# A change to a kernel

A Trainium2 kernel in Tile. Each change is traced through the code before it is run; then its result is given, and at the end why.

## The inputs

From the reference program:

~~~python
D_MODEL = 1024
BATCH = 1
SEQ = 1024
DEPTH = 1
CHUNK = 64
HEAD_DIM = 64
MIX_WIDTH = D_MODEL
A_HEADS = (MIX_WIDTH // 2) // HEAD_DIM
A_KV_HEADS = 2
A_GROUP = A_HEADS // A_KV_HEADS
A_WINDOW = 128
A_BAND_CHUNKS = -(-A_WINDOW // CHUNK) + 1
B_HEADS = (MIX_WIDTH - A_HEADS * HEAD_DIM) // HEAD_DIM
B_LEFT_CHUNKS = 8
B_BAND_CHUNKS = B_LEFT_CHUNKS + 1
B_MAX_REL = 128
D_FF = 4 * D_MODEL
EPS = 1e-6
NEG_INF = -1e30
QA_W = A_HEADS * HEAD_DIM
KA_W = A_KV_HEADS * HEAD_DIM
QB_W = B_HEADS * HEAD_DIM
PROJ_W = QA_W + 2 * KA_W + 3 * QB_W
kernel_name = "hybrid_swa_sink_chunk_relpos_block"
_drawn_inputs = setup_inputs
def setup_inputs(seed: int = 0) -> dict:
    key = jax.random.key(seed)
    ks = jax.random.split(key, 13)
    f32 = jnp.float32
    def nrm(k, shape, scale):
        return jax.random.normal(k, shape, f32) * scale
    return {
        "x": nrm(ks[0], (BATCH, SEQ, D_MODEL), 1.0),
        "norm1_g": 1.0 + nrm(ks[1], (DEPTH, D_MODEL), 0.02),
        "w_in": nrm(ks[2], (DEPTH, D_MODEL, PROJ_W), D_MODEL ** -0.5),
        "sinks_a": nrm(ks[3], (DEPTH, A_HEADS), 0.5),
        "rel_bias_b": nrm(ks[4], (DEPTH, B_HEADS, 2 * B_MAX_REL + 1), 0.1),
        "out_norm_a_g": 1.0 + nrm(ks[5], (DEPTH, QA_W), 0.02),
        "out_norm_b_g": 1.0 + nrm(ks[6], (DEPTH, QB_W), 0.02),
        "w_out": nrm(ks[7], (DEPTH, MIX_WIDTH, D_MODEL), MIX_WIDTH ** -0.5),
        "norm2_g": 1.0 + nrm(ks[8], (DEPTH, D_MODEL), 0.02),
        "w_ff1": nrm(ks[9], (DEPTH, D_MODEL, D_FF), D_MODEL ** -0.5),
        "w_ff2": nrm(ks[10], (DEPTH, D_FF, D_MODEL), D_FF ** -0.5),
        "final_norm_g": 1.0 + nrm(ks[11], (D_MODEL,), 0.02),
    }
def setup_inputs(seed=0):
    import zlib
    import numpy as np
    out = dict(_drawn_inputs(seed))
    spreads = {}
    factors = {'out_norm_a_g': 5.267, 'out_norm_b_g': 5.081, 'norm2_g': 3.961, 'final_norm_g': 2.823}
    for name, (base, spread) in spreads.items():
        noise = np.random.default_rng([zlib.crc32(name.encode()), seed]).standard_normal(out[name].shape)
        drawn = base * np.exp(spread * noise) if base else spread * noise
        out[name] = __import__('jax').numpy.asarray(drawn.astype(out[name].dtype))
    for name, factor in factors.items():
        out[name] = (out[name] * factor).astype(out[name].dtype)
    return out
~~~

## The kernel

This version passes the check below. Parts that the changes do not touch are left out, as marked.

~~~python
from contextlib import ExitStack
import concourse.bass as bass
import concourse.tile as tile
from concourse import mybir
from concourse._compat import with_exitstack
from concourse.masks import make_identity
F32 = mybir.dt.float32
F32R = mybir.dt.float32r
AF = mybir.ActivationFunctionType
ALU = mybir.AluOpType
PSUM = bass.MemoryType.PSUM
DRAM = bass.MemoryType.DRAM
P = 128
SEQ = 1024
D = 1024
NK = D // P
TB = SEQ // P
HALF = 512
DFF = 4096
NF = DFF // P
HD = 64
EPS = 1e-6
NEG = -1e30
BIG = 3e38
QA0, KA0, VA0, QB0, KB0, VB0 = 0, 512, 640, 768, 1280, 1792
NPAGES = 35
# ... lines 27 to 34 stand in the diff
    ctx: ExitStack,
    tc: tile.TileContext,
    x: bass.AP,
    xT: bass.AP,
    norm1_g: bass.AP,
    w_in: bass.AP,
    sinks: bass.AP,
    relb: bass.AP,
    dist: bass.AP,
# ... lines 44 to 50 left out
):
    nc = tc.nc
    cp = ctx.enter_context(tc.tile_pool(name="cp", bufs=1))
    main = ctx.enter_context(tc.tile_pool(name="main", bufs=1))
    small = ctx.enter_context(tc.tile_pool(name="small", bufs=4))
    dp = ctx.enter_context(tc.tile_pool(name="dp", bufs=1, space=DRAM))
    def f(ap):
        return ap.bitcast(F32)
    def page(shape, name, dt=F32R):
        return main.tile(shape, dt, tag="pg", bufs=NPAGES, name=name)
    def stage(shape, name):
        return main.tile(shape, F32, tag="ws", bufs=3, name=name)
    ident = cp.tile([P, P], F32, name="ident")
    make_identity(nc, ident)
    ones = cp.tile([P, 1], F32, name="ones")
    nc.vector.memset(ones, 1.0)
    eps4 = cp.tile([P, 1], F32, name="eps4")
    nc.vector.memset(eps4, EPS / 4)
    nsink = cp.tile([P, 8], F32, name="nsink")
    psink = cp.tile([P, 8], F32, name="psink")
    ogc = cp.tile([P, 8], F32, name="ogc")
    g1c = cp.tile([P, 8], F32, name="g1c")
# ... lines 73 to 78 stand in the diff
            if pe_order["last"] is not None:
                dep = mybir.DependencyInfo(mybir.DependencyClass.NoSync, mybir.DependencyReason.DATA)
                tc.add_manual_dep(ins.ins, pe_order["last"], dep, reason="program order")
            pe_order["last"] = ins.ins.name
    def matmul(*args, **kw):
        pe(nc.tensor.matmul(*args, **kw))
    def transpose(*args):
        pe(nc.tensor.transpose(*args))
    def split_l(engine, lo, full, hi):
        engine.tensor_tensor(lo, full, f(hi), ALU.subtract)
    def rstd(ss, n, width, name, r=None):
        if r is None:
            r = small.tile([P, width], F32, tag=f"rs{width}", name=f"r_{name}")
        u = small.tile([P, width], F32, tag=f"ru{width}", name=f"u_{name}")
        w = small.tile([P, width], F32, tag=f"rw{width}", name=f"w_{name}")
        q = small.tile([P, width], F32, tag=f"rq{width}", name=f"q_{name}")
        nc.scalar.activation(u, ss, AF.Sqrt, bias=eps4, scale=1.0 / (4 * n))
        nc.vector.tensor_scalar(w, ss, 1.0 / (4 * n), EPS / 4, ALU.mult, ALU.add)
        nc.vector.reciprocal(q, u)
        nc.vector.tensor_tensor(w, w, q, ALU.mult)
        nc.vector.tensor_tensor(w, w, u, ALU.add)
        nc.vector.reciprocal(r, w)
        return r
    def mm3(ps, a, b, start, stop):
# ... lines 103 to 119 stand in the diff
    sp_ = ExitStack()
    sp = sp_.enter_context(tc.tile_pool(name="sp", bufs=1))
    sps = sp_.enter_context(tc.tile_pool(name="sps", bufs=1, space=PSUM))
    r1 = cp.tile([P, TB], F32, name="r1")
# ... lines 124 to 147 stand in the diff
        nc.scalar.activation(R1[:, t * HALF : (t + 1) * HALF], tp, AF.Copy)
    def project(acc, w, t, ks=range(NK)):
# ... lines 150 to 161 stand in the diff
            nc.vector.tensor_tensor(f(st[:, 1]), acc, R1[:, c], ALU.mult)
        nc.scalar.activation(st[:, 0], f(st[:, 1]), AF.Copy)
        if kind[0] == "q":
            split_l(low_engine, st[:, 1], f(st[:, 1]), st[:, 0])
            for s in range(2):
                flip = s if kind == "q" else int(kind[1])
                for hl in range(2):
                    half = hl ^ flip
                    nc.sync.dma_start(f(dst[s][half * HD : (half + 1) * HD, c]), f(st[s * HD : (s + 1) * HD, hl]))
        else:
            split_l(low_engine, dst[2][:, c], f(st[:, 1]), st[:, 0])
            for s in range(2):
                for rep in range(2):
                    nc.sync.dma_start(f(dst[s][rep * HD : (rep + 1) * HD, c]), f(st[s * HD : (s + 1) * HD, 0]))
    def turn_v(st, name, dst, t, psum, tag, bufs):
        tp = psum.tile([P, 4, 2, HD], F32, tag=tag, bufs=bufs, name=f"vt_{name}_{t}")
        for b in range(4):
            transpose(tp[:, b].rearrange("p a c -> p (a c)"), f(st[:, 0, b * P : (b + 1) * P]), ident)
# ... lines 180 to 210 stand in the diff
    dbase = at.tile([P, 2 * P], F32, name="dbase")
    padF = [at.tile([P, 2, 2 * P], F32R, name=f"padF{i}") for i in range(1)]
    padL = [at.tile([P, 2, 2 * P], F32R, name=f"padL{i}") for i in range(2)]
    for T in padF:
        nc.gpsimd.memset(f(T[:, :, P:]), 0.0)
# ... lines 216 to 238 stand in the diff
    def scores(kind, i, Q, K, flip, S):
        k0, n = window(kind, i)
        if n > 512:
            parts = [(S[:, 0, :320], 0, 320), (S[:, 1, :320], 320, 320)]
        else:
            w = max(n, 2 * P)
            parts = [(S[:, 0, :w], 0, w)]
        low = slice(flip * HD, (flip + 1) * HD)
        for hl in range(2):
            rows = low if hl else slice(0, P)
            for dst, o, w in parts:
# ... lines 250 to 264 left out
    def stats(name):
        return [small.tile([P, 4], F32, tag=t, name=f"{t}_{name}") for t in ("nm", "sm", "rc")]
    def split_transposed(tp, T, lo, hi):
        nc.scalar.activation(T[:, 0, lo:hi], tp, AF.Copy)
        split_l(nc.vector, T[:, 1, lo:hi], tp, T[:, 0, lo:hi])
    sq = {}
    class Pair:
        def __init__(self, kind, j, Q, K, V, y=None):
            self.kind, self.j, self.Q, self.K, self.V, self.y = kind, j, Q, K, V, y
            self.m = j if kind == "A" else 4 + j
            self.bias, self.out = [], {}
        def biases(self):
            if self.bias:
                return self.bias
            for s in range(2):
                h = 2 * self.j + s
                b = at.tile([P, 5 * P], F32, tag="bias", bufs=2, name=f"b_{self.kind}{h}")
                if self.kind == "A":
                    nc.gpsimd.tensor_scalar(b[:, : 2 * P], dbase, 2.0 ** -(h + 1), None, ALU.mult)
                else:
                    nc.sync.dma_start(b, relb[h])
                    nc.gpsimd.memset(b[:HD, 5 * P - HD :], NEG)
                    nc.gpsimd.memset(b[HD:, :HD], NEG)
                self.bias.append(b)
            return self.bias
        def rows(self, t):
            if t not in self.out:
                self.out[t] = (
                    at.tile([P, HALF], F32, tag="Y", bufs=2, name=f"Y{self.m}_{t}"),
                    at.tile([P, HALF], F32, tag="yc", bufs=1, name=f"yc{self.m}_{t}"),
                )
            return self.out[t]
        def finish(self, t):
            Y, yc = self.out[t]
            c = slice(t * HALF, (t + 1) * HALF)
            if self.j == 0 and t == 0:
                sq[self.kind] = page([P, SEQ], f"sq{self.kind}", F32)
# ... lines 302 to 307 stand in the diff
            if self.y is None:
                nc.sync.dma_start(yd[self.m, :, c], Y)
            else:
                split_y(self.y, c, Y, self.m)
    class UnitA:
        def __init__(self, pair, i0):
            self.pair, self.i0, self.name = pair, i0, f"A{pair.j}_{i0}"
            self.first = [lambda s=s: self.score(s) for s in range(2)]
            self.second = [lambda: self.turn(0), lambda: self.turn(1), lambda: self.apply(0), lambda: self.apply(1)]
            self.P = {}
            self.T = {}
            self.banks = [[x for x in ((i0 - 1, (0,)), (i0 + 1, (1,))) if x[0] >= 0], [(i0, (0, 1))]]
        def score(self, s):
            p, j = self.pair, self.pair.j
# ... lines 322 to 328 stand in the diff
            for b in range(2):
                c = slice(2 * s + b, 2 * s + b + 1)
                self.P[b, s] = exponentials(
                    "A", self.i0 + b, p.biases()[s], nsink[:, h : h + 1],
                    self.S[:, s, b : b + 1], pt[:, b * 2 * P : (b + 1) * 2 * P], self.nm[:, c], self.sm[:, c],
                )
            if s == 0:
                return
            es = small.tile([P, 2, 2], F32, tag="es", name=f"es_{self.name}")
            sink = psink[:, 2 * j : 2 * j + 2].unsqueeze(2).to_broadcast([P, 2, 2])
            nc.vector.tensor_tensor(es, self.nm.rearrange("p (a b) -> p a b", a=2), sink, ALU.add)
            nc.scalar.activation(es, es, AF.Exp)
            nc.vector.tensor_tensor(self.sm, self.sm, es.rearrange("p a b -> p (a b)"), ALU.add)
            nc.vector.reciprocal(self.rc, self.sm)
            for (b, s), (k0, n, q) in self.P.items():
                engine = nc.gpsimd if (b, s) in POOL_NORM else nc.vector
# ... lines 345 to 351 stand in the diff
                    for s in range(2):
                        k0, _, q = self.P[b, s]
                        transpose(tp[:, col : col + P], q[:, (kb - k0) * P : (kb - k0 + 1) * P], ident)
                        col += P
            split_transposed(tp[:, :col], T, 0, col)
        def apply(self, u):
            p = self.pair
            if u == 0:
                self.av = aps.tile([P, 2, 2, P], F32, tag="av", bufs=1, name=f"av_{self.name}")
            av = self.av.rearrange("p a b c -> p (a b c)")
            col = 0
            for n, (kb, qs) in enumerate(self.banks[u]):
                w = 2 * P * len(qs)
                for hl in range(2):
                    matmul(
                        av[:, qs[0] * 2 * P : qs[0] * 2 * P + w], p.V[kb // 4][:, kb % 4, p.j // 2],
                        self.T[u][:, hl, col : col + w],
                        start=u == 0 and n == 0 and hl == 0, stop=u == 1 and hl == 1, skip_group_check=True,
                    )
                col += w
            if u == 0:
                return
            ym, yc = p.rows(self.i0 // 4)
            c = slice(self.i0 % 4 * P, (self.i0 % 4 + 2) * P)
            v = lambda a: a.rearrange("p (a b) -> p a b", a=2)
            for s in range(2):
                row = slice(s * HD, (s + 1) * HD)
                nc.scalar.activation(v(yc[row, c]), self.av[HD:, :, s, :], AF.Copy)
                nc.vector.tensor_tensor(v(ym[row, c]), self.av[:HD, :, s, :], v(yc[row, c]), ALU.add)
            if self.i0 % 4 == 2:
                p.finish(self.i0 // 4)
    class UnitB:
        def __init__(self, pair, s, t):
            self.pair, self.s, self.t, self.h = pair, s, t, 2 * pair.j + s
            self.i0, self.name = 4 * t, f"B{self.h}_{t}"
            self.kbs = list(range(max(0, self.i0 - 4), self.i0 + 4))
            self.first = [lambda b=b: self.score(b) for b in range(4)]
            self.second = [lambda n=n: self.step(n) for n in range(len(self.kbs) + 1)]
            self.P = {}
            self.T = {}
        def score(self, b):
            p, h = self.pair, self.h
            if b == 0:
# ... lines 395 to 401 stand in the diff
            )
            nc.vector.reciprocal(self.rc[:, c], self.sm[:, c])
            nc.vector.tensor_scalar(q[:, :n], q[:, :n], self.rc[:, c], None, ALU.mult)
        def step(self, n):
            if n < len(self.kbs):
                self.turn(self.kbs[n])
            if n > 0:
                self.apply(self.kbs[n - 1])
        def span(self, kb):
            return range(max(kb, self.i0), min(kb + 4, self.i0 + 3) + 1)
        def turn(self, kb):
            qs = self.span(kb)
            w = len(qs) * P
            tp = aps.tile([P, HALF], F32, tag="w", bufs=3, name=f"pt_{self.name}_{kb}")
            for n, i in enumerate(qs):
                k0, _, q = self.P[i]
                transpose(tp[:, n * P : (n + 1) * P], q[:, (kb - k0) * P : (kb - k0 + 1) * P], ident)
            c0 = (qs[0] - self.i0) * P
            if w == P:
                front = c0 == 0
                pads = padF if front else padL
                T = pads[pad_count[front] % len(pads)]
                pad_count[front] += 1
                lo = 0 if front else P
                c0 -= lo
# ... lines 427 to 433 stand in the diff
            p = self.pair
            first, last = kb == self.kbs[0], kb == self.kbs[-1]
            if first:
                self.av = aps.tile([P, HALF], F32, tag="av", bufs=1, name=f"av_{self.name}")
            T, c0, w = self.T[kb]
            for hl in range(2):
                matmul(
                    self.av[:, c0 : c0 + w], p.V[kb // 4][:, kb % 4, self.s], T[:, hl, :w],
                    start=first and hl == 0, stop=last and hl == 1, skip_group_check=True,
                )
            if not last:
                return
            ym, yc = p.rows(self.t)
            row = slice(self.s * HD, (self.s + 1) * HD)
# ... lines 448 to 454 stand in the diff
        nc.scalar.activation(y[0][:, c], src, AF.Copy, scale=gain)
        nc.vector.scalar_tensor_tensor(y[1][:, c], src, gain, f(y[0][:, c]), ALU.mult, ALU.subtract)
    def group_rstd(kind, psum, tag, bufs, r):
        ps = psum.tile([P, TB], F32, tag=tag, bufs=bufs, name=f"ss_{kind}")
        for tb in range(TB):
            matmul(ps[:, tb : tb + 1], sq[kind][:, tb * P : (tb + 1) * P], ones, start=True, stop=True)
        return rstd(ps, HALF, TB, f"g{kind}", r)
    nc.scalar.dma_start(dbase, dist)
    nc.scalar.dma_start(ogc, og)
    nc.scalar.dma_start(psink, sinks.partition_broadcast(P))
    nc.vector.tensor_scalar(nsink, psink, -1.0, None, ALU.mult)
    def load_y(m):
        st = stage([P, SEQ], f"sty{m}")
        nc.sync.dma_start(st, yd[m])
        y = [page([P, SEQ], f"y{hl}_{m}") for hl in range(2)]
        split_y(y, slice(0, SEQ), st, m)
        return y
    def out_weight(m):
        return load_weight(w_out[m * P : (m + 1) * P, :], [P, D], f"o{m}", pool)
    hres = []
    def out_proj(ys, ws, rr, tb, dh, psum, tag, bufs, name):
        c = slice(dh * HALF, (dh + 1) * HALF)
        h = hres[tb][:, c]
        ps = psum.tile([P, HALF], F32, tag=tag, bufs=bufs, name=f"op_{name}_{tb}_{dh}")
        for q, (y, w) in enumerate(zip(ys, ws)):
            mm3(
                ps, [v[:, tb * P : (tb + 1) * P] for v in y], [v[:, c] for v in w],
                q == 0, q == 3,
            )
            if q == 3:
                nc.vector.scalar_tensor_tensor(h, ps, rr[:, tb : tb + 1], h, ALU.mult, ALU.add)
            yield
    class Filler:
# ... lines 488 to 495 stand in the diff
                    next(item[1])
                    item[2] = True
        def step(self):
            while self.queue:
                self.ready(2)
                try:
                    next(self.queue[0][1])
                    return
                except StopIteration:
                    self.queue.pop(0)
        def steps(self, n):
            self.due += n
            while self.due >= 1:
                self.due -= 1
                self.step()
# ... lines 511 to 516 left out
        for r, work in enumerate(unit.second):
# ... lines 518 to 522 left out
    def out_proj_a():
        ys, ws = [], []
        for m in range(4):
            ys.append(load_y(m))
            ws.append(out_weight(m))
        yield
        for tb in range(TB):
            hres.append(page([P, D], f"h{tb}", F32))
            nc.sync.dma_start(hres[tb], x[tb * P : (tb + 1) * P, :])
            for dh in range(2):
# ... lines 533 to 552 stand in the diff
        while len(ahead) < n and todo:
            unit, name, _ = todo.pop(0)
# ... lines 555 to 565 stand in the diff
        ahead.remove(unit)
        interleave(unit, list(look_ahead(LOOK_AHEAD if unit.name[0] == "A" else 1)), n_fill)
    fill.finish("out")
    rB = small.tile([P, TB], F32, tag="rB", bufs=1, name="rB")
    ap_.close()
    mp = ctx.enter_context(tc.tile_pool(name="mp", bufs=1, reuse_waits="tile"))
    mps = ctx.enter_context(tc.tile_pool(name="mps", bufs=1, space=PSUM, reuse_waits="tile"))
    def page2(shape, name):
        return mp.tile(shape, F32R, tag="pg2", bufs=8, name=name)
    g2b = mp.tile([P, D], F32, tag="gb", name="g2b")
    nc.sync.dma_start(g2b, norm2_g.partition_broadcast(P))
    r2 = cp.tile([P, TB], F32, name="r2")
    n2T = []
    def norm2(tb):
        h = hres[tb]
        tmp = main.tile([P, D], F32, tag="tst", bufs=2, name=f"n2_{tb}")
        nc.vector.tensor_tensor(tmp, h, g2b, ALU.mult)
        t, c = tb // 4, slice((tb % 4) * P, (tb % 4 + 1) * P)
        if tb % 4 == 0:
            new = page if t == 0 else page2
            n2T.append([[new([P, 2, HALF], f"n2T{t}{hl}{g}") for g in range(4)] for hl in range(2)])
        for g in range(2):
            tp = mps.tile([P, 4, P], F32, tag="f2", bufs=2, name=f"tp_{tb}_{g}")
            for k in range(4):
                transpose(tp[:, k, :], tmp[:, (4 * g + k) * P : (4 * g + k + 1) * P], ident)
            for q in range(2):
                hi, lo = (n2T[t][hl][2 * g + q][:, :, c] for hl in range(2))
                nc.scalar.activation(hi, tp[:, 2 * q : 2 * q + 2], AF.Copy)
                split_l(nc.vector, lo, tp[:, 2 * q : 2 * q + 2], hi)
        ss = small.tile([P, 1], F32, tag="ss", name=f"ss2_{tb}")
        junk = main.tile([P, D], F32, tag="tst", bufs=2, name=f"jk_{tb}")
        nc.scalar.activation(junk, h, AF.Square, accum_out=ss)
        nc.vector.tensor_scalar(ss, ss, 1.0 / D, EPS, ALU.mult, ALU.add)
        nc.vector.reciprocal(r2[:, tb : tb + 1], ss)
    ys, ws = [], []
    for m in range(4, 8):
        ys.append(load_y(m) if m < 7 else y7)
        ws.append(out_weight(m))
    def out_proj_b(tb):
        return [out_proj(ys, ws, rB, tb, dh, mps, "mm", 4, "B") for dh in range(2)]
    def run(steps, n=4):
        for _ in range(n):
            next(steps)
    head = out_proj_b(0) + out_proj_b(1)[:1]
# ... lines 610 to 618 stand in the diff
        for steps in out_proj_b(tb):
            run(steps)
# ... lines 621 to 627 stand in the diff
        ps = mps.tile([P, HALF], F32, tag="mm", bufs=4, name=f"f1_{fi}_{t}")
        for k in range(NK):
            n = [n2T[t][hl][k // 2][:, k % 2, :] for hl in range(2)]
            mm3(ps, (w[0][:, k], w[1][:, k]), n, k == 0, k == NK - 1)
        c = slice(t * HALF, (t + 1) * HALF)
        rl = mp.tile([P, HALF], F32, tag="rl", bufs=3, name=f"rl_{fi}_{t}")
        nc.scalar.activation(rl, ps, AF.Relu)
        nc.vector.scalar_tensor_tensor(rl, ps, 0.0, rl, ALU.max, ALU.mult)
        nc.scalar.activation(u[0][:, c], rl, AF.Copy)
        split_l(nc.vector, u[1][:, c], rl, u[0][:, c])
# ... lines 638 to 671 stand in the diff
    for g in groups:
        if pending is None:
            w1s = [w1(fi) for fi in g]
            us = [hidden(fi) for fi in g]
            for t in range(2):
                for n, fi in enumerate(g):
                    ff1(fi, t, w1s[n], us[n])
                    if (t, n) == (0, 0):
                        norm2(TB - 1)
        else:
            us = []
            for fi in g:
                w, u = w1(fi), hidden(fi)
                for t in range(2):
                    ff1(fi, t, w, u)
# ... lines 687 to 698 stand in the diff
def _lay_out(inputs):
    import numpy as np
    a = {n: np.ascontiguousarray(v) for n, v in inputs.items()}
    rel = a["rel_bias_b"][0]
    far = np.repeat(rel[:, 256:], 512, axis=1)
    ext = np.concatenate([far, rel[:, 255:0:-1]], axis=1)
    band = np.stack([ext[:, 127 - p : 127 - p + 640] for p in range(128)], axis=1)
    d = -np.abs(128 + np.arange(128)[:, None] - np.arange(256)[None, :]).astype(np.float32)
# ... lines 707 to 715 left out
def build(arrays):
    import concourse.bacc as _bacc
    nc = _bacc.Bacc("TRN2", target_bir_lowering=False, num_devices=1)
    args = [nc.dram_tensor(f"in_{n}_dram", arrays[n].shape, F32, kind="ExternalInput").ap() for n in _INS]
    args.append(nc.dram_tensor("out_0_dram", (SEQ, D), F32, kind="ExternalOutput").ap())
# ... lines 721 to 729 left out
~~~

## The check

Each version is built for the chip and then run in the instruction-level simulator with its race detector on. The run must end, and the outputs must be finite and agree with the reference within bounds. A version can fail by a data race, a semaphore race, a deadlock, NaN or inf, wrong values, a read of memory that it has not written, or a refusal by the build. The simulator fills memory that was never written with NaN and refuses most reads of bytes that still belong to an earlier tile. Tile gives a tile its slot at its first write; tiles of one tag take their slots in the order in which the code first writes them, while other ready work may be reordered; a deadlock over slots is found when the kernel is built. The race detector takes semaphore waits and drains, with what follows from them, as order. Queue order serves between TensorE's matmuls and transposes, except in the row-tile case below; on another engine it does not order a compute instruction's write after an earlier compute instruction's read, whatever the distance. It also counts as data races, when nothing orders them, two engines on one PSUM bank and 32-partition quadrant, reads included; two matmuls from different row tiles of one tiling mode into one bank and quadrant; and two Pool instructions in which different Q7 cores both read or both write the same 16 partitions, the cores being counted from each operand's start partition. A wait on an engine's compute instruction covers its earlier compute instructions. Most reads of SBUF or PSUM bytes last written under another tensor's name are refused, padding included.

## Change 1, to the kernel above

~~~diff
--- before.py
+++ after.py
@@ -27,8 +27,9 @@
 FG = 2
 LOOK_AHEAD = 2
 START_FILL = 3
-A_FILL = 6
-B_FILL = (8, 16)
+A_FILL = 7
+B_FILL = (10, 15)
+LAST_FILL = ((9, 9), (13, 12))
 POOL_NORM = ((1, 0), (1, 1))
 @with_exitstack
 def kernel_body(
@@ -73,6 +74,14 @@
     nc.scalar.dma_start(g1c, norm1_g)
     warm = cp.tile([P, 1], F32, name="warm")
     nc.scalar.activation(warm, eps4, AF.Sqrt)
+    last_load = [None]
+    def load(dst, src, mark=False):
+        ins = nc.sync.dma_start(dst, src)
+        if last_load[0] is not None:
+            dep = mybir.DependencyInfo(mybir.DependencyClass.NoSync, mybir.DependencyReason.DATA)
+            tc.add_manual_dep(ins.ins, last_load[0], dep, reason="program order")
+        if mark:
+            last_load[0] = ins.ins.name
     pe_order = {"on": False, "last": None}
     def pe(ins):
         if pe_order["on"]:
@@ -103,17 +112,22 @@
         matmul(ps, a[0], b[0], start=start, stop=False)
         matmul(ps, a[0], b[1], start=False, stop=False)
         matmul(ps, a[1], b[0], start=False, stop=stop)
-    def load_weight(src, shape, name, low_engine, parts=1, between=()):
+    def load_weight(src, shape, name, low_engine, cuts=1, pieces=1):
         st = stage(shape, f"st_{name}")
         w = [page(shape, f"w{hl}_{name}") for hl in range(2)]
-        n = shape[1] // parts
-        for i in range(parts):
-            c = slice(i * n, (i + 1) * n)
-            nc.sync.dma_start(st[:, c], src[:, c])
-            nc.scalar.activation(w[0][:, c], st[:, c], AF.Copy)
-            split_l(low_engine, w[1][:, c], st[:, c], w[0][:, c])
-            if i < len(between):
-                between[i]()
+        def steps():
+            n = shape[1] // cuts
+            for i in range(0, shape[1], n):
+                load(st[:, i : i + n], src[:, i : i + n])
+                for j in range(i, i + n, n // pieces):
+                    c = slice(j, j + n // pieces)
+                    nc.scalar.activation(w[0][:, c], st[:, c], AF.Copy)
+                    split_l(low_engine, w[1][:, c], st[:, c], w[0][:, c])
+                yield
+        if cuts > 1:
+            return w, steps()
+        for _ in steps():
+            pass
         return w
     yd = dp.tile([8, P, SEQ], F32, name="yd")
     ap_ = ExitStack()
@@ -124,24 +138,25 @@
     R1 = page([P, SEQ], "R1", F32)
     xT_src = xT.rearrange("(k p) s -> p k s", p=P)
     nT = [[[page([P, 2, HALF], f"nT{t}{hl}{g}") for g in range(4)] for hl in range(2)] for t in range(2)]
-    def load_xT(t, g):
-        xs = sp.tile([P, 2, HALF], F32, tag="xs", bufs=6, name=f"xs{t}{g}")
-        for k in range(2):
-            nc.sync.dma_start(xs[:, k], xT_src[:, 2 * g + k, t * HALF : (t + 1) * HALF])
-        for k in range(2):
-            gain = g1c[:, 2 * g + k : 2 * g + k + 1]
-            hi = nT[t][0][g][:, k]
-            nc.scalar.activation(hi, xs[:, k], AF.Copy, scale=gain)
-            nc.vector.scalar_tensor_tensor(nT[t][1][g][:, k], xs[:, k], gain, f(hi), ALU.mult, ALU.subtract)
+    xs = {}
+    def load_xT(t, k):
+        if k % 2 == 0:
+            xs[t] = sp.tile([P, 2, HALF], F32, tag="xs", bufs=6, name=f"xs{t}{k // 2}")
+        src = xs[t][:, k % 2]
+        nc.sync.dma_start(src, xT_src[:, k, t * HALF : (t + 1) * HALF])
+        gain = g1c[:, k : k + 1]
+        hi, lo = (nT[t][hl][k // 2][:, k % 2] for hl in range(2))
+        nc.scalar.activation(hi, src, AF.Copy, scale=gain)
+        nc.vector.scalar_tensor_tensor(lo, src, gain, f(hi), ALU.mult, ALU.subtract)
     def token_scales(t):
         ss = small.tile([P, 4], F32, tag="ss4", name=f"ss1_{t}")
         for b in range(4):
             tb = 4 * t + b
-            xs = sp.tile([P, D], F32, tag="xr", bufs=4, name=f"xr{tb}")
-            nc.sync.dma_start(xs, x[tb * P : (tb + 1) * P, :])
-            nc.scalar.activation(xs, xs, AF.Square, accum_out=ss[:, b : b + 1])
-        c = slice(4 * t, 4 * t + 4)
-        rstd(ss, D, 4, f"n1_{t}", r1[:, c])
+            xr = sp.tile([P, D], F32, tag="xr", bufs=4, name=f"xr{tb}")
+            load(xr, x[tb * P : (tb + 1) * P, :], True)
+            nc.scalar.activation(xr, xr, AF.Square, accum_out=ss[:, b : b + 1])
+        rstd(ss, D, 4, f"n1_{t}", r1[:, 4 * t : 4 * t + 4])
+    def scales_along(t):
         tp = sps.tile([P, HALF], F32, tag="r", bufs=2, name=f"r1_{t}")
         for b in range(4):
             transpose(tp[:, b * P : (b + 1) * P], r1[:, 4 * t + b : 4 * t + b + 1].to_broadcast([P, P]), ident)
@@ -150,12 +165,15 @@
         for k in ks:
             n = [nT[t][hl][k // 2][:, k % 2, :] for hl in range(2)]
             mm3(acc, (w[0][:, k], w[1][:, k]), n, k == 0, k == NK - 1)
-    def place(acc, kind, name, dst, t, psum, tag, bufs, low_engine):
-        st = main.tile([P, 2, HALF], F32R, tag="tst", bufs=2, name=f"ts_{name}_{t}")
+    def place(acc, kind, name, dst, t, low_engine):
+        if name == "vA":
+            st = page([P, 2, HALF], f"ts_{name}_{t}")
+        else:
+            st = main.tile([P, 2, HALF], F32R, tag="tst", bufs=2, name=f"ts_{name}_{t}")
         c = slice(t * HALF, (t + 1) * HALF)
         if kind == "v":
             nc.vector.tensor_tensor(f(st[:, 0]), acc, R1[:, c], ALU.mult)
-            return lambda: turn_v(st, name, dst, t, psum, tag, bufs)
+            return lambda *where: turn_v(st, name, dst, t, *where)
         if kind[0] == "q":
             nc.vector.scalar_tensor_tensor(f(st[:, 1]), acc, HD**-0.5, R1[:, c], ALU.mult, ALU.mult)
         else:
@@ -180,31 +198,75 @@
         hi = dst[t][:, :, :, :HD]
         nc.scalar.activation(hi, tp, AF.Copy)
         split_l(nc.vector, dst[t][:, :, :, HD:], tp, hi)
-    def proj_weight(c0, name, low_engine, *parts):
-        return load_weight(w_in[:, c0 : c0 + P].rearrange("(k p) c -> p k c", p=P), [P, NK, P], name, low_engine, *parts)
+    def proj_weight(c0, name, low_engine, *cuts):
+        return load_weight(w_in[:, c0 : c0 + P].rearrange("(k p) c -> p k c", p=P), [P, NK, P], name, low_engine, *cuts)
     def new_q(name):
         return [page([P, SEQ], f"Q{name}{s}") for s in range(2)]
     def new_k(name):
         return [page([P, SEQ], f"K{name}{s}") for s in range(3)]
     def new_v(name):
         return [page([P, 4, 2, 2 * HD], f"V{name}{t}") for t in range(2)]
+    def in_proj(c0, kind, name, dst, new):
+        w = proj_weight(c0, name, nc.gpsimd)
+        yield
+        later = None
+        for t in range(2):
+            acc = aps.tile([P, HALF], F32, tag="w", bufs=3, name=f"ip_{name}_{t}")
+            for k in range(NK):
+                project(acc, w, t, (k,))
+                if k == 2 and later:
+                    later(aps, "w", 3)
+                if k == NK - 1:
+                    if t == 0:
+                        dst.extend(new(name))
+                    later = place(acc, kind, name, dst, t, nc.gpsimd)
+                yield
+        if later:
+            yield
+            yield
+            later(aps, "w", 3)
     dve, pool = nc.vector, nc.gpsimd
     KA, VA, Q = new_k("A"), new_v("A"), new_q("A0")
     first = [("k", KA0, "kA", KA), ("q0", QA0, "qA0", Q), ("v", VA0, "vA", VA)]
-    wts = [proj_weight(KA0, "kA", dve, 2, (lambda: load_xT(0, 0), lambda: load_xT(0, 1)))]
-    wts.append(proj_weight(QA0, "qA0", pool, 2, (lambda: load_xT(0, 2), lambda: load_xT(0, 3))))
-    wts.append(proj_weight(VA0, "vA", pool))
-    for g in range(4):
-        load_xT(1, g)
+    def load_steps(plan):
+        for work in plan:
+            if isinstance(work, int):
+                load_xT(0, work)
+            else:
+                next(work)
+    pe_order["on"] = True
+    wk, k_steps = proj_weight(KA0, "kA", dve, 4)
+    wq, q_steps = proj_weight(QA0, "qA0", pool, 2)
+    load_steps([0, k_steps, 1, k_steps, 2, 3, k_steps, q_steps, 4, 5, k_steps, 6, q_steps, 7])
+    wts = [wk, wq, proj_weight(VA0, "vA", pool)]
     token_scales(0)
+    for k in range(NK):
+        load_xT(1, k)
     token_scales(1)
-    for t in range(2):
-        for (kind, c0, name, dst), w in zip(first, wts):
-            acc = sps.tile([P, HALF], F32, tag="ip", bufs=6, name=f"ip_{name}_{t}")
-            project(acc, w, t)
-            later = place(acc, kind, name, dst, t, sps, "r", 2, nc.vector)
-            if later:
-                later()
+    def first_acc(n, t):
+        return sps.tile([P, HALF], F32, tag="ip", bufs=6, name=f"ip_{first[n][2]}_{t}")
+    def first_place(n, t, acc):
+        kind, _, name, dst = first[n]
+        return place(acc, kind, name, dst, t, nc.vector)
+    accs = [first_acc(n, 0) for n in range(3)]
+    for n, ks in ((0, range(6)), (1, range(4)), (0, (6, 7)), (1, range(4, 8)), (2, range(8))):
+        project(accs[n], wts[n], 0, ks)
+    scales_along(0)
+    turns = [first_place(n, 0, accs[n]) for n in range(3)]
+    accs = [first_acc(n, 1) for n in range(3)]
+    project(accs[0], wts[0], 1)
+    project(accs[1], wts[1], 1)
+    Qs = [Q, [], [], []]
+    ahead_A1 = in_proj(QA0 + P, "q0", "qA1", Qs[1], new_q)
+    next(ahead_A1)
+    project(accs[2], wts[2], 1, (0, 1))
+    turns[2](sps, "r", 2)
+    project(accs[2], wts[2], 1, (2, 3))
+    scales_along(1)
+    first_place(0, 1, accs[0])
+    first_place(1, 1, accs[1])
+    project(accs[2], wts[2], 1, range(4, NK))
+    turn_last = first_place(2, 1, accs[2])
     sp_.close()
     aps = ap_.enter_context(tc.tile_pool(name="aps", bufs=1, space=PSUM, reuse_waits="tile"))
     at = ap_.enter_context(tc.tile_pool(name="at", bufs=1, reuse_waits="tile"))
@@ -216,23 +278,6 @@
     for T in padL:
         nc.gpsimd.memset(f(T[:, :, :P]), 0.0)
     pad_count = [0, 0]
-    def in_proj(c0, kind, name, dst):
-        w = proj_weight(c0, name, nc.gpsimd)
-        yield
-        later = None
-        for t in range(2):
-            acc = aps.tile([P, HALF], F32, tag="w", bufs=3, name=f"ip_{name}_{t}")
-            for k in range(NK):
-                project(acc, w, t, (k,))
-                if k == 2 and later:
-                    later()
-                if k == NK - 1:
-                    later = place(acc, kind, name, dst, t, aps, "w", 3, nc.gpsimd)
-                yield
-        if later:
-            yield
-            yield
-            later()
     def window(kind, i):
         nb = min(i, 1 if kind == "A" else 4) + 1
         return i - nb + 1, nb * P
@@ -302,6 +347,9 @@
             acc = sq[self.kind][:, c]
             if self.j == 0:
                 nc.gpsimd.tensor_tensor(acc, Y, Y, ALU.mult)
+            elif self.m == 7 and t == 1:
+                nc.scalar.activation(yc, Y, AF.Square)
+                nc.vector.tensor_tensor(acc, acc, yc, ALU.add)
             else:
                 nc.gpsimd.tensor_tensor(yc, Y, Y, ALU.mult)
                 nc.gpsimd.tensor_tensor(acc, acc, yc, ALU.add)
@@ -322,7 +370,7 @@
             if s == 0:
                 self.nm, self.sm, self.rc = stats(self.name)
                 self.S = aps.tile([P, 2, 2, 2 * P], F32, tag="S", bufs=2, name=f"S_{self.name}")
-            pt = at.tile([P, 5 * P], F32, tag="P", bufs=7, name=f"P_{self.name}_{s}")
+            pt = at.tile([P, 5 * P], F32, tag="P", bufs=5, name=f"P_{self.name}_{s}")
             h = 2 * j + s
             for b in range(2):
                 scores("A", self.i0 + b, p.Q[s], (p.K[j // 2], p.K[2]), j // 2, self.S[:, s, b : b + 1])
@@ -345,7 +393,7 @@
                 engine.tensor_scalar(q[:, :n], q[:, :n], self.rc[:, 2 * s + b : 2 * s + b + 1], None, ALU.mult)
         def turn(self, u):
             tp = aps.tile([P, HALF], F32, tag="w", bufs=3, name=f"pt_{self.name}_{u}")
-            T = self.T[u] = at.tile([P, 2, HALF], F32R, tag="PT", bufs=2, name=f"T_{self.name}_{u}")
+            T = self.T[u] = at.tile([P, 2, HALF], F32R, tag="PT", bufs=3, name=f"T_{self.name}_{u}")
             col = 0
             for kb, qs in self.banks[u]:
                 for b in qs:
@@ -395,7 +443,7 @@
                 self.nm, self.sm, self.rc = stats(self.name)
             c = slice(b, b + 1)
             S = aps.tile([P, 2, 512], F32, tag="S", bufs=2, name=f"S_{self.name}_{b}")
-            pt = at.tile([P, 5 * P], F32, tag="P", bufs=7, name=f"P_{self.name}_{b}")
+            pt = at.tile([P, 5 * P], F32, tag="P", bufs=5, name=f"P_{self.name}_{b}")
             scores("B", self.i0 + b, p.Q[self.s], (p.K[self.s], p.K[2]), self.s, S)
             k0, n, q = self.P[self.i0 + b] = exponentials(
                 "B", self.i0 + b, p.biases()[self.s], BIG, S, pt, self.nm[:, c], self.sm[:, c],
@@ -427,7 +475,7 @@
                 split_transposed(tp[:, :w], T, lo, lo + P)
                 w = 2 * P
             else:
-                T = at.tile([P, 2, HALF], F32R, tag="PT", bufs=2, name=f"T_{self.name}_{kb}")
+                T = at.tile([P, 2, HALF], F32R, tag="PT", bufs=3, name=f"T_{self.name}_{kb}")
                 split_transposed(tp[:, :w], T, 0, w)
             self.T[kb] = (T, c0, w)
         def apply(self, kb):
@@ -448,7 +496,8 @@
             nc.scalar.activation(ym[row], self.av[:HD], AF.Copy)
             nc.scalar.activation(yc[row], self.av[HD:], AF.Copy)
             if self.s:
-                nc.gpsimd.tensor_tensor(ym, ym, yc, ALU.add)
+                engine = nc.vector if p.m == 7 and self.t == 1 else nc.gpsimd
+                engine.tensor_tensor(ym, ym, yc, ALU.add)
                 p.finish(self.t)
     def split_y(y, c, src, m):
         gain = ogc[:, m : m + 1]
@@ -488,8 +537,8 @@
         def __init__(self):
             self.queue = []
             self.due = 0.0
-        def add(self, name, work):
-            self.queue.append([name, work, False])
+        def add(self, name, work, started=False):
+            self.queue.append([name, work, started])
         def ready(self, n):
             for item in self.queue[:n]:
                 if not item[2]:
@@ -533,20 +582,20 @@
                 yield from out_proj(ys, ws, rA, tb, dh, aps, "w", 3, "A")
     fill = Filler()
     units = []
-    Qs = [Q] + [new_q(f"A{j}") for j in range(1, 4)]
+    fill.add("A1", ahead_A1, True)
     for j in range(4):
-        if j:
-            fill.add(f"A{j}", in_proj(QA0 + j * P, f"q{j // 2}", f"qA{j}", Qs[j]))
+        if j > 1:
+            fill.add(f"A{j}", in_proj(QA0 + j * P, f"q{j // 2}", f"qA{j}", Qs[j], new_q))
         pair = Pair("A", j, Qs[j], KA, VA)
         units += [(UnitA(pair, i0), f"A{j}", A_FILL) for i0 in range(0, TB, 2)]
     y7 = [page([P, SEQ], f"y{hl}_7") for hl in range(2)]
     for j in range(4):
-        Q, K, V = new_q(f"B{j}"), new_k(f"B{j}"), new_v(f"B{j}")
-        fill.add(f"B{j}", in_proj(KB0 + j * P, "k", f"kB{j}", K))
-        fill.add(f"B{j}", in_proj(QB0 + j * P, "q", f"qB{j}", Q))
-        fill.add(f"B{j}", in_proj(VB0 + j * P, "v", f"vB{j}", V))
+        Q, K, V = [], [], []
+        fill.add(f"B{j}", in_proj(KB0 + j * P, "k", f"kB{j}", K, new_k))
+        fill.add(f"B{j}", in_proj(QB0 + j * P, "q", f"qB{j}", Q, new_q))
+        fill.add(f"B{j}", in_proj(VB0 + j * P, "v", f"vB{j}", V, new_v))
         pair = Pair("B", j, Q, K, V, y7 if j == 3 else None)
-        units += [(UnitB(pair, s, t), f"B{j}", B_FILL[t]) for t in range(2) for s in range(2)]
+        units += [(UnitB(pair, s, t), f"B{j}", B_FILL[t] if j < 3 else LAST_FILL[t][s]) for t in range(2) for s in range(2)]
     fill.add("out", out_proj_a())
     ahead = []
     def look_ahead(n):
@@ -555,11 +604,12 @@
             fill.finish(name)
             ahead.append(unit)
             yield from unit.first
-    pe_order["on"] = True
     todo = list(units)
-    for piece in look_ahead(LOOK_AHEAD):
+    for n, piece in enumerate(look_ahead(LOOK_AHEAD)):
         piece()
         fill.steps(START_FILL)
+        if n == 1:
+            turn_last(aps, "w", 3)
     for unit, name, n_fill in units:
         if unit.name == "B2_0":
             rA = group_rstd("A", aps, "w", 3, None)
@@ -610,9 +660,8 @@
     for steps in head:
         run(steps, 3)
     group_rstd("B", mps, "f2", 2, rB)
-    for steps in head[:2]:
+    for steps in head:
         run(steps, 1)
-    run(head[2], 1)
     run(out_proj_b(1)[1])
     norm2(0)
     for tb in range(2, TB):
@@ -621,7 +670,7 @@
         norm2(tb - 1)
     def w1(fi):
         src = w_ff1[:, fi * P : (fi + 1) * P].rearrange("(k p) c -> p k c", p=P)
-        return load_weight(src, [P, NK, P], f"f1_{fi}", pool)
+        return load_weight(src, [P, NK, P], f"f1_{fi}", pool, 1, 2)
     def hidden(fi):
         return [page([P, SEQ], f"u{hl}_{fi}") for hl in range(2)]
     def ff1(fi, t, w, u):
@@ -638,34 +687,51 @@
     def w2(fi):
         return load_weight(w_ff2[fi * P : (fi + 1) * P, :], [P, D], f"f2_{fi}", pool)
     gfb = []
-    def ff2(us, ws, last):
-        n = len(us)
+    def ff2(us, ws):
+        for tb in range(TB):
+            ps = mps.tile([P, 2, HALF], F32, tag="f2", bufs=2, name=f"f2_{tb}")
+            for dh in range(2):
+                ff2_block(ps[:, dh], us, ws, tb, slice(dh * HALF, (dh + 1) * HALF))
+            h = hres[tb]
+            nc.vector.scalar_tensor_tensor(
+                h, ps.rearrange("p a b -> p (a b)"), r2[:, tb : tb + 1], h, ALU.mult, ALU.add
+            )
+    def ff2_block(ps, us, ws, tb, c):
+        for q, (u, w) in enumerate(zip(us, ws)):
+            mm3(
+                ps, [v[:, tb * P : (tb + 1) * P] for v in u], [v[:, c] for v in w],
+                q == 0, q == len(us) - 1,
+            )
+    def ff2_final(us, ws):
         for tb in range(TB):
             h = hres[tb]
-            r = r2[:, tb : tb + 1]
-            name = f"{tb}_{last}"
-            ps = mps.tile([P, 2, HALF], F32, tag="f2", bufs=2, name=f"f2_{name}")
+            tmp = main.tile([P, D], F32, tag="tst", bufs=2, name=f"fo_{tb}")
+            base = eps4
+            cuts = [0, 512, 1024] if tb < TB - 1 else [0, 512, 768, 1024]
+            for n, (lo, hi) in enumerate(zip(cuts, cuts[1:])):
+                c = slice(lo, hi)
+                ps = mps.tile([P, hi - lo], F32, tag="mm", bufs=4, name=f"fl_{tb}_{n}")
+                ff2_block(ps, us, ws, tb, c)
+                nc.vector.scalar_tensor_tensor(h[:, c], ps, r2[:, tb : tb + 1], h[:, c], ALU.mult, ALU.add)
+                ss = small.tile([P, 1], F32, tag="ssf", bufs=6, name=f"ssf_{tb}_{n}")
+                nc.scalar.activation(tmp[:, c], h[:, c], AF.Square, accum_out=ss)
+                nc.vector.tensor_tensor(h[:, c], h[:, c], gfb[0][:, c], ALU.mult)
+                if hi < D:
+                    part = small.tile([P, 1], F32, tag="bsf", bufs=4, name=f"bsf_{tb}_{n}")
+                    nc.vector.tensor_scalar(part, ss, 1.0 / (4 * D), base, ALU.mult, ALU.add)
+                    base = part
+            u, w, q, r = (small.tile([P, 1], F32, tag=f"{t}f", name=f"{t}f_{tb}") for t in "uwqr")
+            nc.scalar.activation(u, ss, AF.Sqrt, bias=base, scale=1.0 / (4 * D))
+            nc.vector.tensor_scalar(w, ss, 1.0 / (4 * D), base, ALU.mult, ALU.add)
+            nc.vector.reciprocal(q, u)
+            nc.vector.scalar_tensor_tensor(w, w, q, u, ALU.mult, ALU.add)
+            nc.vector.reciprocal(r, w)
             for dh in range(2):
                 c = slice(dh * HALF, (dh + 1) * HALF)
-                for q, (u, w) in enumerate(zip(us, ws)):
-                    mm3(
-                        ps[:, dh], [v[:, tb * P : (tb + 1) * P] for v in u], [v[:, c] for v in w],
-                        q == 0, q == n - 1,
-                    )
-            if not last:
-                nc.vector.scalar_tensor_tensor(h, ps.rearrange("p a b -> p (a b)"), r, h, ALU.mult, ALU.add)
-                continue
-            ss = small.tile([P, 2], F32, tag="ssf", name=f"ssf_{tb}")
-            tmp = main.tile([P, D], F32, tag="tst", bufs=2, name=f"fo_{tb}")
-            for dh in range(2):
-                c = slice(dh * HALF, (dh + 1) * HALF)
-                nc.vector.scalar_tensor_tensor(h[:, c], ps[:, dh], r, h[:, c], ALU.mult, ALU.add)
-                nc.scalar.activation(tmp[:, c], h[:, c], AF.Square, accum_out=ss[:, dh : dh + 1])
-            nc.vector.tensor_tensor(ss[:, :1], ss[:, :1], ss[:, 1:], ALU.add)
-            rf = rstd(ss[:, :1], D, 1, f"nf_{tb}")
-            for dh in range(2):
-                c = slice(dh * HALF, (dh + 1) * HALF)
-                nc.vector.scalar_tensor_tensor(tmp[:, c], h[:, c], rf, gfb[0][:, c], ALU.mult, ALU.mult)
+                if dh:
+                    nc.scalar.activation(tmp[:, c], h[:, c], AF.Copy, scale=r)
+                else:
+                    nc.vector.tensor_scalar(tmp[:, c], h[:, c], r, None, ALU.mult)
                 nc.sync.dma_start(out[tb * P : (tb + 1) * P, c], tmp[:, c])
     groups = [range(g, g + FG) for g in range(0, NF - 4, FG)] + [range(NF - 4, NF)]
     pending = None
@@ -687,12 +753,12 @@
                 us.append(u)
         ws = [w2(fi) for fi in g]
         if pending:
-            ff2(*pending, False)
+            ff2(*pending)
         pending = (us, ws)
         if g is groups[0]:
             gfb.append(mp.tile([P, D], F32, tag="gb", name="gfb"))
             nc.sync.dma_start(gfb[0], final_g.partition_broadcast(P))
-    ff2(*pending, True)
+    ff2_final(*pending)
 _INS = [
     "x", "xT", "norm1_g", "w_in", "sinks_a", "relb", "dist", "og", "w_out", "norm2_g", "w_ff1", "w_ff2", "final_norm_g",
 ]
~~~

### Trace

1. Hunks in order:
 - Fill counts: `A_FILL` 7, `B_FILL` (10, 15), new `LAST_FILL`.
 - `load` orders SP loads behind marked ones.
 - `load_weight` gains `cuts`/`pieces` and may return a generator. `load_xT` goes per k. `scales_along` is split off.
 - `place` stages vA in a page instead of `tst`. `in_proj` moves up and takes `new`.
 - The prologue is reordered; PE program order is on from the start.
 - m == 7, t == 1 squares on ScalarE and adds on VectorE.
 - Tag `P` goes 7 → 5 bufs (twice), tag `PT` 2 → 3 (twice).
 - `Filler.add` gains `started`; lists Q, K, V fill lazily; `turn_last` moves into the first look-ahead.
 - w1 conversion is in two pieces; `ff2` is split into `ff2` and `ff2_final`, with tags `mm`, `ssf`, `bsf`, `uf`, `wf`, `qf`, `rf`.

2. `load`: `tc.add_manual_dep(ins.ins, last_load[0], ...)` points only at an earlier marked load. Marked ones are the eight xr loads. Each xr slot (bufs=4) frees after a ScalarE Square, which needs nothing later. Closed by `nc.scalar.activation(xr, xr, AF.Square, ...)`.

3. Prologue coverage. The plan runs k_steps 4 times (cuts=4), q_steps 2 times, and xT 0 to 7 once each. With cuts=4, n = 2 and i = 0,2,4,6. All of wk and wq is written before the projections. xs[t] is renewed at even k, and `src` is taken straight after. The generators stop one `next` short of their end, but only the final yield remains.

4. PSUM in the prologue: `ip` 6 + `r` 2 = 8 banks. accs take 3 + 3, `r` takes r1_0, vt_vA_0, r1_1. In order and in range. Is the accumulation of kA split by qA0 (ks 0-5, then 6-7) a problem? Each acc is its own bank, so qA0's start flag cannot clear kA's bits; the Trainium skill's PSUM page confines the zero region to one bank.

5. vA staging: page ts_vA_1 is written before `sp_.close()` and read by `turn_last(aps, "w", 3)` after piece 1. Does any apply read VA block 4-7 before that? Applies come only in the main loop, after the look-ahead. Closed. Initial pages: R1 1, nT 16, weights 6, KA 3, Q 2, VA 2, ts 2, qA1 weights 2 = 34 of 35.

6. Lazy lists: `Pair("B", j, Q, K, V)` stores the list objects; `dst.extend(new(name))` fills the same objects at t == 0, before `place` is called. `fill.finish(name)` precedes each unit's scores. A1 is queued with started=True, its first `next` already taken. Closed.

7. Tag `P`, 7 → 5. A UnitA holds 2 tiles, a UnitB 4 (`pt = at.tile(... tag="P", bufs=5 ...)` for b = 0..3). They are released by that unit's own `turn` transposes, which are in `second`. Look-ahead is 2 units while the current unit is an A. Start: two A units, 4 tiles, fits. Middle trip: current 2, next 2, new 2 = 6. The sixth waits on the current unit's turns. The new unit's scores need only S (2 bufs) on PE, so PE goes on to those turns. No cycle there.

8. Crossing from A to B. Units 0-15 are A, 16 is B0_0, 17 is B1_0. In unit 14 (A3_4), unit 16 is scored; with unit 15's 2 tiles there are 6 tiles for 5 slots once unit 14's are free. Unit 16's score(3) waits for unit 15's turns, with its S slot occupied. This alone can resolve in unit 15.

9. Unit 15 (A3_6): its name begins with "A", so `look_ahead(2)` runs with ahead = [16], pops 17, and its four scores are interleaved into unit 15's work. Once unit 15's turns release its 2 tiles, unit 16 holds 4 slots and unit 17's score(0) the fifth. Score(1) of unit 17: matmuls write S slot x, but its pt has no slot. Score(2): S slot y (score(0)'s is free), no pt either. Score(3): its matmuls need an S slot, and both are held.

10. What frees S slot x? `exponentials(..., S, pt, ...)` must read S and deliver q in pt. Its body is left out, but whichever way the bias is added, the exponentials land in pt and come from S, so S is not released before pt has a slot. What frees a pt slot? Unit 16's `turn`, e.g. kb=0 reading P[0]. That is in unit 16's `second`, run only when the main loop reaches unit 16.

11. Can PE do unit 16's turn first? `pe` adds a dependency from each TensorE instruction to the previous one, with `pe_order["on"] = True`. Unit 17's score(3) matmuls were written earlier, during unit 15. So: score(3) matmul → S slot → exponentials of score(1) → pt slot → unit 16 turn(0) → program order behind the score(3) matmul. A cycle. The order inside `interleave` is partly left out, but the look-ahead list is passed to the call for unit 15, so its pieces come before unit 16's work.

12. Cross-check with 7 bufs: unit 16's 4 + scores 0, 1, 2 = 7. Score(3) holds an S slot without pt, and no further scores are asked of PE before unit 16's turns. That fits exactly, so the count agrees with the version that passes. With 5, two tiles are stuck, which fills both S slots.

13. Remaining places. `PT` 3 adds 4096 B and `P` gives back 5120 B, so space falls. The m == 7 ops are SBUF with matching start partitions; yc is rewritten only after ym has been added. `ff2_final`: "mm" tiles take one bank each, and cuts 512/768/1024 cover D. `base` starts at eps4 = EPS/4 and collects ss/(4D), so u and w get the full sum. h is multiplied by gfb after its Square, and r scales it: same value. `scalar_tensor_tensor(w, w, q, u, mult, add)` gives w*q+u, as before. `ssf` bufs=6 covers 3 parts of one block. No fault.

14. Weighing: numbers and races look sound; the one fault is the slot cycle at the A-to-B hand-over, over tags `P` and `S` with PE program order, independent of timing. Slot deadlocks are found at build. Forecast: deadlock. The doubt left is in the hidden `interleave` and `exponentials` bodies.

Verdict before the run: it deadlocks (chance of passing: 14 in 100).

### Result

The version deadlocked.

~~~text
DeadlockException: Deadlock detected!
Tile b_B2_2498 (needed by I-2499, InstDMACopy from kernel.py::330) is waiting for a slot of tag 'bias' of pool 'at' (bufs=2); all of that tag's slots are held by b_B0_1908, b_B1_1912.
Tile st_kB3_2785 (needed by I-2788, InstDMACopy from kernel.py::79) is waiting for a slot of tag 'ws' of pool 'main' (bufs=3); all of that tag's slots are held by st_kB2_2156, st_qB2_2366, st_vB2_2569.
Tile P_B1_0_1_2032 (needed by I-2035, InstCustomDveAnt from kernel.py::307) is waiting for a slot of tag 'P' of pool 'at' (bufs=5); all of that tag's slots are held by P_B0_0_0_1905, P_B0_0_1_1932, P_B0_0_2_1951, P_B0_0_3_1988, P_B1_0_0_2013.
Tile S_B1_0_3_2083 (needed by I-2085, InstMatmult from kernel.py::93) is waiting for a slot of tag 'S' of pool 'aps' (bufs=2); all of that tag's slots are held by S_B1_0_1_2031, S_B1_0_2_2050.
Tile w1_kB2_2158 (needed by I-2161, InstTensorTensor from kernel.py::97) is waiting for a slot of tag 'pg' of pool 'main' (bufs=35); all of that tag's slots are held by KkB00_1193, KkB01_1194, KkB02_1195, KkB10_1837, KkB11_1838, KkB12_1839, QqB00_1408, QqB01_1409, QqB10_2064, QqB11_2065, R1_90, VvB00_1615, VvB01_1616, nT000_91, nT001_92, nT002_93, nT003_94, nT010_95, nT011_96, nT012_97, nT013_98, nT100_99, nT101_100, nT102_101, nT103_102, nT110_103, nT111_104, nT112_105, nT113_106, sqA_778, w0_kB2_2157, w0_qB1_1749, w0_vB1_1970, w1_qB1_1750, w1_vB1_1971.
If the tiles on a line above must be live at the same time, raise bufs= for their tag or give some of them another tag.
  line 793, in kernel: nc = build(arrays)
  line 787, in build: with tile.TileContext(nc, schedule_with_timeline_sim=True) as tc:
~~~

## Trying a fix

Steps 9 to 11 found it: P_B1_0_1 waits while B0_0's four tiles and P_B1_0_0 fill the five P slots; S_B1_0_1 and S_B1_0_2 then keep S_B1_0_3's matmul, written before B0_0's turns, from starting. The bias, ws and pg lines likely follow.

~~~diff
--- before.py
+++ after.py
@@ -615,5 +615,5 @@
             rA = group_rstd("A", aps, "w", 3, None)
         ahead.remove(unit)
-        interleave(unit, list(look_ahead(LOOK_AHEAD if unit.name[0] == "A" else 1)), n_fill)
+        interleave(unit, list(look_ahead(LOOK_AHEAD if todo and todo[0][0].name[0] == "A" else 1)), n_fill)
     fill.finish("out")
     rB = small.tile([P, TB], F32, tag="rB", bufs=1, name="rB")
~~~

A B unit is now scored only while the unit just before it is worked on, so B1_0's scores mix with B0_0's turns, which free P slots. Five P and three PT buffers stay, with no added space. The left-out interleave must spread the scores: a B unit at t = 1 frees its first P tile only at turn(4), and four scores ahead of that would block again. The new fill counts against 35 pages are the other risk. Chance of passing: 68 in 100.

The patched version passed the check.

The patched version passed the check; it was not run on a chip. The patch cures the fault: while A3_4 runs no B unit is scored, and B1_0's scores are written only while B0_0 is the unit being worked on. It gives up that overlap and keeps five `P` and three `PT` buffers. The forecast rested on the left-out `interleave` spreading the scores. Raising `bufs=5` on both `pt` lines is another place to mend, if space is found for it.

## Why change 1 failed

The rule comes from the code and the message: a slot's release must not stand behind, in forced program order, an instruction that cannot start before that release. Here the order comes from `tc.add_manual_dep(ins.ins, pe_order["last"], ...)`. The earlier kernel had the same look-ahead and the same order between TensorE instructions at this hand-over; seven `P` buffers protected it.

On a chip. The build stops while the instructions are being ordered, so no program exists and nothing reaches a chip.

The trace in hindsight. The forecast of a deadlock was right, and steps 9 to 11 decided it.

Step 12 is wrong in two places. "That fits exactly": seven left one slot spare, since 4 + 2 = 6 is enough when scores 2 and 3 each hold an `S` slot. "With 5, two tiles are stuck": 4 + 1 = 5 leaves the tiles of scores 1, 2 and 3 without a `P` slot; two of these scores hold `S`.

Step 10 inferred the drain of `S` from the left-out body of `exponentials`, and step 11 the order inside `interleave`; the message agrees with both. Step 13's finding of no other fault agrees with the passing run of the patched version.

To carry over. When a change lowers a tag's `bufs`, or has units scored further ahead, with TensorE held to program order, count at the unit hand-over the live tiles plus those of the scores written ahead of the turns that free the live ones; where each score takes an `S` tile of its own, as in `UnitB`, at most as many of these scores may lack a slot as the score tag has buffers.
